# A change to a kernel

A Trainium2 kernel in Tile. Each change is traced through the code before it is run; then its result is given, and at the end why.

## The reference

~~~python
import math
import jax, jax.numpy as jnp
from jax import lax
import numpy as np
D_MODEL = 1024
BATCH = 1
SEQ = 2048
DEPTH = 1
PLE_DIM = 256
ROPE_THETA = 10000.0
RMS_EPS = 1e-6
Q_BLOCK = 128
D_MIX = D_MODEL
DIFF_WIDTH = D_MIX // 2
DIFF_HEADS = 4
DIFF_HD = DIFF_WIDTH // (2 * DIFF_HEADS)
MLA_WIDTH = D_MIX - DIFF_WIDTH
MLA_HEADS = 8
MLA_NOPE = 64
MLA_ROPE = 32
MLA_V = MLA_WIDTH // MLA_HEADS
MLA_Q_LORA = 384
MLA_KV_LORA = 128
SPLIT_SIZES = (DIFF_WIDTH, DIFF_WIDTH, DIFF_WIDTH, DIFF_WIDTH,
               MLA_Q_LORA, MLA_KV_LORA, MLA_ROPE, MLA_WIDTH)
D_IN = sum(SPLIT_SIZES)
kernel_name = "hymba_diffattn_mla_parallel_heads"
def rms_norm(x, g):
    xf = x.astype(jnp.float32)
    y = xf * lax.rsqrt(jnp.mean(xf * xf, axis=-1, keepdims=True) + RMS_EPS)
    return (y * g.astype(jnp.float32)).astype(x.dtype)
def rope(x, pos):
    d = x.shape[-1]
    inv = ROPE_THETA ** (-jnp.arange(0, d, 2, dtype=jnp.float32) / d)
    ang = pos.astype(jnp.float32)[..., None] * inv
    cos = jnp.cos(ang)[:, :, None, :]
    sin = jnp.sin(ang)[:, :, None, :]
    xf = x.astype(jnp.float32)
    x1, x2 = xf[..., : d // 2], xf[..., d // 2:]
    return jnp.concatenate([x1 * cos - x2 * sin, x2 * cos + x1 * sin], axis=-1).astype(x.dtype)
def to_blocks(t):
    b, s = t.shape[:2]
    return t.reshape(b, s // Q_BLOCK, Q_BLOCK, *t.shape[2:]).swapaxes(0, 1)
def from_blocks(t):
    nb, b, blk = t.shape[:3]
    return t.swapaxes(0, 1).reshape(b, nb * blk, *t.shape[3:])
def causal_probs(scores, start, seq):
    q_idx = start + jnp.arange(Q_BLOCK)
    k_idx = jnp.arange(seq)
    mask = k_idx[None, :] <= q_idx[:, None]
    return jax.nn.softmax(jnp.where(mask, scores, -jnp.inf), axis=-1)
def diff_attention(q, k, v, lam, pos):
    b, s, h, _, d = q.shape
    q = rope(q.reshape(b, s, 2 * h, d), pos).reshape(b, s, h, 2, d)
    k = rope(k.reshape(b, s, 2 * h, d), pos).reshape(b, s, h, 2, d)
    scale = d ** -0.5
    def block(args):
        qb, start = args
        sc = jnp.einsum('bqhmd,bkhmd->mbhqk', qb, k).astype(jnp.float32) * scale
        pr = causal_probs(sc, start, s)
        a = pr[0] - lam * pr[1]
        return jnp.einsum('bhqk,bkhe->bqhe', a.astype(v.dtype), v)
    starts = jnp.arange(s // Q_BLOCK) * Q_BLOCK
    return from_blocks(lax.map(block, (to_blocks(q), starts)))
def mla_attention(q_nope, q_rope, k_nope, k_rope, v):
    s = q_nope.shape[1]
    scale = (MLA_NOPE + MLA_ROPE) ** -0.5
    def block(args):
        qn, qr, start = args
        sc = (jnp.einsum('bqhd,bkhd->bhqk', qn, k_nope)
              + jnp.einsum('bqhr,bkr->bhqk', qr, k_rope)).astype(jnp.float32) * scale
        pr = causal_probs(sc, start, s)
        return jnp.einsum('bhqk,bkhd->bqhd', pr.astype(v.dtype), v)
    starts = jnp.arange(s // Q_BLOCK) * Q_BLOCK
    return from_blocks(lax.map(block, (to_blocks(q_nope), to_blocks(q_rope), starts)))
def setup_inputs(seed: int = 0) -> dict:
    key = jax.random.key(seed)
    ks = jax.random.split(key, 16)
    nrm = jax.random.normal
    f32 = jnp.float32
    x = nrm(ks[0], (BATCH, SEQ, D_MODEL), f32)
    p = nrm(ks[1], (DEPTH, BATCH, SEQ, PLE_DIM), f32)
    offset = jax.random.randint(ks[2], (BATCH, 1), 0, 1024, dtype=jnp.int32)
    positions = (offset + jnp.arange(SEQ, dtype=jnp.int32)[None, :]).astype(jnp.int32)
    norm_g = 1.0 + 0.02 * nrm(ks[3], (DEPTH, D_MODEL), f32)
    w_in = nrm(ks[4], (DEPTH, D_MODEL, D_IN), f32) * D_MODEL ** -0.5
    diff_lambda = 0.1 * nrm(ks[5], (DEPTH, 4, DIFF_HD), f32)
    diff_subln_g = 1.0 + 0.02 * nrm(ks[6], (DEPTH, 2 * DIFF_HD), f32)
    mla_q_norm_g = 1.0 + 0.02 * nrm(ks[7], (DEPTH, MLA_Q_LORA), f32)
    w_uq = nrm(ks[8], (DEPTH, MLA_Q_LORA, MLA_HEADS * (MLA_NOPE + MLA_ROPE)), f32) * MLA_Q_LORA ** -0.5
    mla_kv_norm_g = 1.0 + 0.02 * nrm(ks[9], (DEPTH, MLA_KV_LORA), f32)
    w_ukv = nrm(ks[10], (DEPTH, MLA_KV_LORA, MLA_HEADS * (MLA_NOPE + MLA_V)), f32) * MLA_KV_LORA ** -0.5
    w_out = nrm(ks[11], (DEPTH, D_MIX, D_MODEL), f32) * D_MIX ** -0.5
    w_ple = nrm(ks[12], (DEPTH, PLE_DIM, D_MODEL), f32) * PLE_DIM ** -0.5
    w_ple_gate = nrm(ks[13], (DEPTH, D_MODEL, D_MODEL), f32) * D_MODEL ** -0.5
    final_norm_g = 1.0 + 0.02 * nrm(ks[14], (D_MODEL,), f32)
    return {"x": x, "p": p, "positions": positions, "norm_g": norm_g, "w_in": w_in,
            "diff_lambda": diff_lambda, "diff_subln_g": diff_subln_g,
            "mla_q_norm_g": mla_q_norm_g, "w_uq": w_uq, "mla_kv_norm_g": mla_kv_norm_g,
            "w_ukv": w_ukv, "w_out": w_out, "w_ple": w_ple, "w_ple_gate": w_ple_gate,
            "final_norm_g": final_norm_g}
def reference(x, p, positions, norm_g, w_in, diff_lambda, diff_subln_g, mla_q_norm_g, w_uq,
              mla_kv_norm_g, w_ukv, w_out, w_ple, w_ple_gate, final_norm_g):
    b, s, _ = x.shape
    offsets = [int(o) for o in np.cumsum(SPLIT_SIZES)[:-1]]
    h = x
    for i in range(DEPTH):
        n = rms_norm(h, norm_g[i])
        proj = n @ w_in[i]
        dq, dk, dv, dgate, cq, ckv, kr, mgate = jnp.split(proj, offsets, axis=-1)
        lq1, lk1, lq2, lk2 = diff_lambda[i].astype(jnp.float32)
        lam_init = 0.8 - 0.6 * math.exp(-0.3 * i)
        lam = jnp.exp(jnp.sum(lq1 * lk1)) - jnp.exp(jnp.sum(lq2 * lk2)) + lam_init
        od = diff_attention(dq.reshape(b, s, DIFF_HEADS, 2, DIFF_HD),
                            dk.reshape(b, s, DIFF_HEADS, 2, DIFF_HD),
                            dv.reshape(b, s, DIFF_HEADS, 2 * DIFF_HD), lam, positions)
        od = rms_norm(od, diff_subln_g[i]) * (1.0 - lam_init)
        od = od.reshape(b, s, DIFF_WIDTH) * jax.nn.silu(dgate)
        q = (rms_norm(cq, mla_q_norm_g[i]) @ w_uq[i]).reshape(b, s, MLA_HEADS, MLA_NOPE + MLA_ROPE)
        q_nope = q[..., :MLA_NOPE]
        q_rope = rope(q[..., MLA_NOPE:], positions)
        kv = (rms_norm(ckv, mla_kv_norm_g[i]) @ w_ukv[i]).reshape(b, s, MLA_HEADS, MLA_NOPE + MLA_V)
        k_nope, v = kv[..., :MLA_NOPE], kv[..., MLA_NOPE:]
        k_rope = rope(kr[:, :, None, :], positions)[:, :, 0, :]
        om = mla_attention(q_nope, q_rope, k_nope, k_rope, v).reshape(b, s, MLA_WIDTH)
        om = om * jax.nn.silu(mgate)
        h = h + jnp.concatenate([od, om], axis=-1) @ w_out[i]
        h = h + (p[i] @ w_ple[i]) * jax.nn.sigmoid(h @ w_ple_gate[i])
    return rms_norm(h, final_norm_g)
_drawn_inputs = setup_inputs
def setup_inputs(seed=0):
    import zlib
    import numpy as np
    out = dict(_drawn_inputs(seed))
    spreads = {}
    factors = {'norm_g': 4.945,
     'diff_lambda': 3.1,
     'diff_subln_g': 8.0,
     'mla_q_norm_g': 8.0,
     'mla_kv_norm_g': 8.0,
     'final_norm_g': 2.873}
    for name, (base, spread) in spreads.items():
        noise = np.random.default_rng([zlib.crc32(name.encode()), seed]).standard_normal(out[name].shape)
        drawn = base * np.exp(spread * noise) if base else spread * noise
        out[name] = __import__('jax').numpy.asarray(drawn.astype(out[name].dtype))
    for name, factor in factors.items():
        out[name] = (out[name] * factor).astype(out[name].dtype)
    return out
~~~

## The kernel

This version passes the check below. Parts that the changes do not touch are left out, as marked.

~~~python
from contextlib import ExitStack
from functools import partial
import concourse.bass as bass
import concourse.tile as tile
from concourse import mybir
from concourse._compat import with_exitstack
F32 = mybir.dt.float32
F32R = mybir.dt.float32r
BF16 = mybir.dt.bfloat16
I32 = mybir.dt.int32
AF = mybir.ActivationFunctionType
ALU = mybir.AluOpType
AX = mybir.AxisListType
PSUM = bass.MemoryType.PSUM
DRAM = bass.MemoryType.DRAM
P = 128
S = 2048
D = 1024
KT = D // P
NB = S // P
NT = S // 512
# ... lines 22 to 28 left out
MAGIC = 12582912.0
PI_LO = 3.1415925
MARGIN = 20
RHO = 0.95
SLACK = 0.8
QB = 3
HE = 6
WN = 6
PES = 4
PEL = (3,)
SUB = 3
# ... lines 40 to 46 stand in the diff
    fa = fb = 0.0
    while i < len(a) or j < len(b):
        if j >= len(b) or (i < len(a) and fa + a[i][0] / ta <= fb + b[j][0] / tb):
            fa += a[i][0] / ta
            a[i][1]()
            i += 1
        else:
            fb += b[j][0] / tb
            b[j][1]()
            j += 1
@with_exitstack
def tile_hymba(ctx, tc, a, out):
    nc = tc.nc
    V, A, G, T = nc.vector, nc.scalar, nc.gpsimd, nc.tensor
    dram = ctx.enter_context(tc.tile_pool(name="dram", bufs=1, space=DRAM))
    def scratch(name, shape, dt=F32):
        return dram.tile(shape, dt, name=name)
    dq_s = [[scratch(f"dq_s{m}{t}", [2, 4, P, 512]) for t in range(NT)] for m in range(2)]
    dv_s = [scratch(f"dv_s{t}", [512, 512]) for t in range(NT)]
    gate_s = [scratch(f"gate_s{b}", [P, D]) for b in range(NB)]
    tab_s = [scratch(f"tab_s{t}", [2, P, 512]) for t in range(NT)]
    rr_s = scratch("rr_s", [NB, P])
    kr_s = [scratch(f"kr_s{t}", [2, 33, 512]) for t in range(NT)]
    q_s = [[scratch(f"q_s{p}{t}", [2, P, 512]) for t in range(NT)] for p in range(4)]
    k_s = [[scratch(f"k_s{p}{t}", [2, P, 512]) for t in range(NT)] for p in range(4)]
    v_s = [scratch(f"v_s{t}", [4, P, D]) for t in range(NT)]
# ... lines 73 to 78 stand in the diff
    nc.sync.dma_start(out=norm_g, in_=a["norm_g"])
    qg = const.tile([P, 3], F32, name="qg")
    kg = const.tile([P, 1], F32, name="kg")
    ident_b = const.tile([P, P], BF16, name="ident_b")
    mask_b = const.tile([P, P], BF16, name="mask_b")
    ones = const.tile([P, 1], F32, name="ones")
    V.memset(ones, 1.0)
    half = const.tile([P, NB], F32, name="half")
    V.memset(half, -0.5)
    hpi = const.tile([P, 1], F32, name="hpi")
    V.memset(hpi, TWO_PI / 4)
    r_all = const.tile([P, NB], F32, name="r_all")
    neglam = const.tile([P, 1], F32, name="neglam")
    sg = const.tile([P, P], F32, name="sg")
    def rsqrt_mean(dst, ss, n, w):
        V.tensor_scalar(dst, ss, scalar1=1.0 / n, scalar2=EPS, op0=ALU.mult, op1=ALU.add)
        G.tensor_tensor(dst, dst, half[:, :w], op=ALU.pow)
    def split_ps(hi, lo, ps):
        A.copy(hi, ps)
        V.tensor_sub(lo, ps, hi.bitcast(F32))
    xpool = ctx.enter_context(tc.tile_pool(name="xpool", bufs=6))
    KV = {}
    def load_pair(pr):
        def keys(t):
            if t == 0:
                KV[pr] = [xpool.tile([P, 2, NT, 512], F32R, name="kall", tag="big") for _ in range(2)]
            for e in range(2):
                for i in range(2):
                    x = KV[pr][e][:, i, t]
                    nc.sync.dma_start(out=x[0:64].bitcast(F32), in_=k_s[pr][t][i, 64 * e:64 * e + 64])
                    nc.sync.dma_start(out=x[64:97 - i].bitcast(F32), in_=kr_s[t][i, 0:33 - i])
        def vals(t):
            if t == 0:
                v = xpool.tile([P, NT, 4, 2, 130], F32R, name="vall", tag="vbig", bufs=2)
                KV[pr].append(v)
                G.memset(v[:, :, :, :, 128:130].bitcast(F32), 1.0)
# ... lines 115 to 118 left out
        return [lambda t=t: keys(t) for t in range(NT)], [lambda t=t: vals(t) for t in range(NT)]
    def keys_of(pr, e, c):
        return KV[pr][e][:, 0, c], KV[pr][e][:, 1, c]
    QH = {}
    QL = {}
# ... lines 124 to 126 left out
    def load_q(pr, t, tiles=None):
        for e in range(2):
            if tiles is None:
                qh, ql = (home["sb"].tile([P, 512], F32R, name=f"Q{x}", tag=f"Q{x}{e}", bufs=QB) for x in "HL")
            else:
                qh, ql = tiles[:, e, 0], tiles[:, e, 1]
# ... lines 133 to 137 left out
    def prep(pr, t):
        box = {}
        def rmax(e, j, c):
            if (e, j, c) == (e, 0, 0):
                box[e] = home["sb"].tile([P, 4, 4], F32, name="mx", tag="mx", bufs=2)
            q = QH[pr, t, e][0:96, j * P:(j + 1) * P]
            w = 512 if c < t else (j + 1) * P
            pm = home["ps"].tile([P, 512], F32, name="pm", tag=home["tag"])
# ... lines 146 to 155 left out
                m4 = home["sb"].tile([P, 4], F32, name="m4", tag="m4", bufs=2)
                V.reduce_max(m4, box[e][:, :, :t + 1], axis=AX.X)
            pm = home["ps"].tile([P, 512], F32, name="pm4", tag=home["tag"])
# ... lines 159 to 166 left out
    with ExitStack() as c1:
        first = c1.enter_context(ExitStack())
        raw = first.enter_context(tc.tile_pool(name="p1raw", bufs=3))
        tab = first.enter_context(tc.tile_pool(name="p1t", bufs=1))
        sm = first.enter_context(tc.tile_pool(name="p1s", bufs=1))
# ... lines 172 to 175 left out
        ev = c1.enter_context(tc.tile_pool(name="p1ev", bufs=7, side="right"))
        ps = c1.enter_context(tc.tile_pool(name="p1ps", bufs=5, space=PSUM))
        pst = c1.enter_context(tc.tile_pool(name="p1pst", bufs=3, space=PSUM))
# ... lines 179 to 181 left out
        def load_x(t, k):
            if k == 0:
                tg = dict(tag="big") if t < 3 else dict(tag="vbig", bufs=2)
                xh[t] = xpool.tile([P, KT, 512], F32R, name=f"xh{t}", **tg)
                xl[t] = xpool.tile([P, KT, 512], F32R, name=f"xl{t}", **tg)
            xr = (raw if t > 0 else ev).tile([P, 512], F32, name="xr", tag="raw" if t > 0 else "e")
# ... lines 188 to 205 left out
                h = wpool.tile([P, 512], F32R, name="wh", tag="wh")
                l = wpool.tile([P, 512], F32R, name="wl", tag="wl")
# ... lines 208 to 214 left out
            pt = ps.tile([P, 512], F32, name="ps")
# ... lines 216 to 230 left out
        pf = sm.tile([P, NB], F32, name="pf", bufs=1)
# ... lines 232 to 243 left out
        def tables():
# ... lines 245 to 248 left out
            ld = ev.tile([P, 4, 64], F32, name="ld", tag="e")
# ... lines 250 to 263 left out
            for c in range(S // 256):
                sl = slice(c * 256, (c + 1) * 256)
# ... lines 266 to 289 left out
        wg = load_w(1536, 512, also=0)
# ... lines 291 to 294 left out
        def gate_evac(b, pt, c0, w, g0):
            gt = ev.tile([P, 512], F32, name="gt", tag="e")
# ... lines 297 to 309 left out
        wg, wn = wn, load_w(0, 512)
# ... lines 311 to 316 left out
        for m in range(2):
            wg, wn = wn, (load_w(512, 512) if m == 0 else load_w(2560, 272))
# ... lines 319 to 324 left out
                    pt = ps.tile([P, 512], F32, name="ps")
# ... lines 326 to 344 left out
        wg, wn = wn, load_w(2832, 272)
# ... lines 346 to 358 left out
        wg, wn = wn, load_w(2048, 512)
        def k_turn(t):
            tp = pst.tile([P, 512], F32, name="tpk", tag="tp")
# ... lines 362 to 410 left out
        def turn(b):
            t, cx = b // 4, cxs[b]
            if b % 4 == 0:
                cT[t] = xpool.tile([P, 2, 4, 512], F32R, name=f"cT{t}", tag="big")
            tp = pst.tile([P, 4, P], F32, name="tpc", tag="tp")
            for j in range(4):
                T.transpose(tp[:, j], cx[:, j * P:(j + 1) * P], ident)
            o = (b % 4) * P
            split_ps(cT[t][:, 0, :, o:o + P], cT[t][:, 1, :, o:o + P], tp)
        def q_rotary(b):
            t, j = b // 4, b % 4
            pt = ps.tile([P, 512], F32, name="ps")
# ... lines 423 to 440 left out
        def q_turn(b):
            t, j, qn = b // 4, b % 4, qns.pop(b)
            tp = pst.tile([P, 2, P], F32, name="tpq", tag="tp")
            for hf in range(2):
                T.transpose(tp[:, hf], qn[:, hf * P:(hf + 1) * P], ident)
            qh = ev.tile([P, 2, P], F32R, name="qrh", tag="e")
            ql = ev.tile([P, 2, P], F32R, name="qrl", tag="e")
# ... lines 448 to 450 left out
        box = []
        pair0 = load_pair(0)
        home.update(sb=upw, ps=pst, tag="tp", row=partial(ev.tile, tag="e"))
        maxes = []
        def stage():
            if not box:
                box.append(xpool.tile([P, 4, 2, 512], F32R, name="stage", tag="big"))
            box.append(None)
            return box[0][:, len(box) % 4]
        def up(t):
            c = cT[t]
            def keys(pr):
                pk = ps.tile([P, 512], F32, name="ps")
                wh, wl = (x[:, pr * P:(pr + 1) * P] for x in uk[0])
                T.matmul(pk, lhsT=wh, rhs=c[:, 0, 3], start=True, stop=False)
                T.matmul(pk, lhsT=wh, rhs=c[:, 1, 3], start=False, stop=False)
                T.matmul(pk, lhsT=wl, rhs=c[:, 0, 3], start=False, stop=True)
                put(pk, k_s[pr][t])
            def queries(pr):
                pq = ps.tile([P, 512], F32, name="ps")
                for k in range(3):
                    wh, wl = (x[:, k, pr * P:(pr + 1) * P] for x in (uqh, uql))
# ... lines 473 to 481 left out
                pv = ps.tile([P, 512], F32, name="ps")
# ... lines 483 to 491 left out
        turned, fresh, ups = 0, [], []
        for b in range(NB + 3):
            n = min(b, NB, max(0, 2 * (b - 3)))
            if b < NB:
# ... lines 496 to 500 left out
            fresh = list(range(turned, n))
            for x in fresh:
                turn(x)
# ... lines 504 to 506 left out
            if b in (12, 16):
                pair0[0].pop(0)()
            if b == NB:
                q0 = xpool.tile([P, 2, 2, 2, 512], F32R, name="q0", tag="vbig", bufs=2)
                for t in range(2):
                    load_q(0, t, q0[:, t])
                    maxes += [f for x in prep(0, t) for _, _, f in x]
                pair0[1].pop(0)()
                pair0[1].pop(0)()
            ups = ups[n_up:] + [f for t in range(turned // 4, n // 4) for f in up(t)]
            turned = n
        for i, f in enumerate(ups):
# ... lines 519 to 521 left out
            maxes = maxes[2:]
            if len(ups) - 1 - i == 12:
                pair0[0].pop(0)()
                pair0[1].pop(0)()
            if len(ups) - 1 - i == 9:
                pair0[0].pop(0)()
        for g in maxes:
            g()
        pair0[1].pop(0)()
    heads = {}
    def load_head(h):
# ... lines 533 to 550 stand in the diff
        sb = c2.enter_context(tc.tile_pool(name="p2s", bufs=2, reuse_waits="tile"))
        ps_m = c2.enter_context(tc.tile_pool(name="p2psm", bufs=3, space=PSUM, reuse_waits="tile"))
        ps_s = c2.enter_context(tc.tile_pool(name="p2pss", bufs=3, space=PSUM, reuse_waits="tile"))
        ps_o = c2.enter_context(tc.tile_pool(name="p2pso", bufs=1, space=PSUM, reuse_waits="tile"))
        home.update(sb=sb, ps=ps_m, tag="m", row=partial(sb.tile, tag="mr", bufs=4))
        s3 = c2.enter_context(tc.tile_pool(name="p2s3", bufs=6, reuse_waits="tile"))
        waiting = []
        def defer(n, f, who):
            waiting.append([n, f, who])
        def tick():
            for x in waiting:
                x[0] -= 1
            while waiting and min(x[0] for x in waiting) <= 0:
                i = next(i for i, x in enumerate(waiting) if x[0] <= 0)
                waiting.pop(i)[1]()
        sel = wp.tile([P, 65], F32, name="sel")
        V.memset(sel[:, 0:64], 0.0)
        V.memset(sel[:, 64:65], 1.0)
        selh = wp.tile([P, 65], F32R, name="selh")
        V.tensor_copy(selh, sel)
        class Run:
# ... lines 572 to 579 left out
            def scores(self, kc):
                pr, t, e = self.pr, self.t, self.e
                qh, ql = QH[pr, t, e], QL[pr, t, e]
                pt = ps_s.tile([P, 512], F32, name="pst")
                ph = s3.tile([P, 512], F32R, name="ph", tag="ph", bufs=LAG + GAP + 2)
                c, j, o = self.where(kc)
                kh, kl = (x[:, j * P:(j + 1) * P] for x in keys_of(pr, e, c))
                T.matmul(pt[:, o:], lhsT=kh[0:97], rhs=qh[0:97, o:], start=True, stop=False)
                T.matmul(pt[:, o:], lhsT=kh[0:96], rhs=ql[0:96, o:], start=False, stop=False)
                T.matmul(pt[:, o:], lhsT=kl[0:96], rhs=qh[0:96, o:], start=False, stop=(c < t))
# ... lines 590 to 604 left out
            def error(self, kc, pt, ph, o):
                pl = s3.tile([P, 512], F32R, name="pl", tag="pl")
                self.p[kc] = ph, pl
                V.tensor_sub(pl[:, o:], pt[:, o:], ph[:, o:].bitcast(F32))
            def av(self, kc):
# ... lines 610 to 612 left out
                ph, pl = self.p.pop(kc)
                c, j, o = self.where(kc)
                vv = KV[self.pr][2][:, c, j, self.e]
# ... lines 616 to 627 left out
            def store(self):
                while any(x[2] is self for x in waiting):
# ... lines 630 to 639 left out
        def stream(runs):
            seq = [(r, kc) for r in runs for kc in range(r.n)]
            when, at = {}, -1
            first = 0
            for i, (r, kc) in enumerate(seq):
                if kc == 0:
                    first = i
                at = i + LAG if first == 0 else max(i + LAG, first + LAG + GAP + kc // 2)
                when.setdefault(at, []).append(i)
            main, start, late, i = [], [], {}, 0
            while i < len(seq) or any(x >= i for x in when) or any(x >= i for x in late):
# ... lines 651 to 656 left out
                for x in when.get(i, ()):
                    r, kc = seq[x]
                    w = 1 - r.where(kc)[2] / 512
                    main.append((0.47 * w, 0, lambda r=r, kc=kc: r.av(kc)))
                    if kc == r.n - 1:
                        main.append((0.9, 0.7, r.gather))
                        late[i + DROP] = r
                if i in late:
                    main.append((0.4, 0.6, late[i].store))
                i += 1
            assert len(late) == len(runs)
            return main, start
        steps = [(pr, t) for pr in range(4) for t in range(NT)]
        main, start = stream([Run(pr, t, e) for pr, t in steps for e in range(2)])
        side, loads = [], []
        for i, (pr, t) in enumerate(steps):
            early = start[max(0, 2 * (i - QB + 1))]
            if i > 1:
                loads.append((early, lambda pr=pr, t=t: load_q(pr, t)))
# ... lines 676 to 683 left out
        for p in reversed(range(len(main))):
            pe, dve, _ = main[p]
            slack = min(slack + RHO * pe - dve, SLACK)
            while n >= 0 and slack > 0 and start[side[n][0]] - MARGIN >= p:
                pe, dve, _ = side[n][2]
                slack += RHO * pe - dve
                place[n] = max(p, start[max(0, side[n][1])])
                n -= 1
        for n in range(1, len(side)):
            place[n] = max(place[n], place[n - 1])
        tail = load_head(0)
        a0 = start[2 * len(steps) - 2]
        todo = [(p, -1, f) for p, f in loads] + [(p, 0, x[2][2]) for p, x in zip(place, side)] + [(p, 2, x[2]) for p, x in enumerate(main)]
        todo += [(a0 + (len(main) - a0) * j // len(tail), 3, x[1]) for j, x in enumerate(tail)]
        for _, kind, f in sorted(todo, key=lambda x: x[:2]):
            f()
            if kind == 2:
# ... lines 701 to 713 stand in the diff
        s3 = c3.enter_context(tc.tile_pool(name="p3s3", bufs=3, reuse_waits="tile"))
        pp = c3.enter_context(tc.tile_pool(name="p3p", bufs=1, reuse_waits="tile"))
# ... lines 716 to 737 stand in the diff
        def step(new=()):
            for x in late:
                x[0] -= 1
            due = [x for x in late if x[0] <= 0]
            late[:] = [x for x in late if x[0] > 0] + [list(x) for x in new]
            for _, f in due:
                f()
        def block(h, b):
            tasks = []
            t, j = b // 4, b % 4
            n = (b + 1) * P
            nu = (n + 1023) // 1024
            st = {}
            def unit(m, u):
                hd = heads[h]
                if m == 0 and u == 0:
# ... lines 754 to 760 stand in the diff
                    cw = min(512, w - c * 512)
# ... lines 762 to 770 stand in the diff
                V.tensor_reduce(nm[:, m, u:u + 1], pu[:, :w], op=ALU.max, axis=AX.X, negate=True)
                if u == 1:
                    V.tensor_tensor(nm[:, m, 1:2], nm[:, m, 0:1], nm[:, m, 1:2], op=ALU.min)
                def expo():
                    A.activation(st[m][:, u * 1024:u * 1024 + w], pu[:, :w], AF.Exp, bias=nm[:, m, u:u + 1],
                                 accum_out=st["s"][:, m, u:u + 1])
                step([(1, expo)] + ([(2, combine)] if (m, u) == (1, nu - 1) else []))
            def combine():
                ssum, nm = st["s"], st["n"]
                if nu == 2:
                    f = sm.tile([P, 2], F32, name="f", tag="f", bufs=4)
                    V.tensor_sub(f, nm[:, :, 1], nm[:, :, 0])
                    A.activation(f, f, AF.Exp)
# ... lines 784 to 788 left out
                V.scalar_tensor_tensor(cc, ssum[:, 0, 0:1], rc[:, 1:2], neglam, op0=ALU.mult, op1=ALU.mult)
                if nu == 2:
                    V.tensor_mul(f[:, 1:2], f[:, 1:2], cc)
                    sl = slice(0, 1024)
                    for m in range(2):
                        G.tensor_scalar(st[m][:, sl], st[m][:, sl], scalar1=f[:, m:m + 1], scalar2=0.0, op0=ALU.mult,
                                        op1=ALU.add)
                    G.tensor_add(st[0][:, sl], st[0][:, sl], st[1][:, sl])
                sl = slice((nu - 1) * 1024, n)
                V.scalar_tensor_tensor(st[0][:, sl], st[1][:, sl], cc, st[0][:, sl], op0=ALU.mult, op1=ALU.add)
                probs[h, b] = st[0], rc[:, 0:1]
# ... lines 800 to 805 stand in the diff
            st = {}
            nk = 2 * g + 2
            def turn(u):
                if u == 0:
                    st["po"] = ps_o.tile([P, 256], F32, name="pod")
                    st["p"] = [probs[h, 2 * g + j] for j in range(2)]
                tp = ps_t.tile([P, 2, 256], F32, name="tpa", tag="tpa")
                ah = s3.tile([P, 2, 256], F32, name="ah", tag="ah")
                st[u] = ah
                for i in range(2):
                    kc = 2 * u + i
                    for j in range(2):
                        if kc <= 2 * g + j:
                            T.transpose(tp[:, i, j * P:(j + 1) * P], st["p"][j][0][:, kc * P:(kc + 1) * P], ident)
                if u < g:
                    A.copy(ah, tp)
                else:
                    A.copy(ah[:, 0], tp[:, 0])
                    A.copy(ah[:, 1, P:], tp[:, 1, P:])
# ... lines 825 to 835 stand in the diff
                s4 = sb.tile([P, 2], F32, name="s4", tag="s4")
                junk = sb.tile([P, P], F32, name="junkd", tag="junkd", bufs=1)
                for j in range(2):
                    T.transpose(pz[:, j * P:(j + 1) * P], ot[:, j * P:(j + 1) * P], ident)
                zo = sb.tile([P, 256], F32, name="zo", tag="otd", bufs=1)
                A.copy(zo, pz)
                for j in range(2):
                    A.activation(junk, zo[:, j * P:(j + 1) * P], AF.Square, scale=st["p"][j][1], accum_out=s4[:, j:j + 1])
                def scale():
                    zt = sb.tile([P, 2, P], F32, name="ztd", tag="ztd", bufs=1)
                    for j in range(2):
                        V.tensor_mul(s4[:, j:j + 1], s4[:, j:j + 1], st["p"][j][1])
                        V.scalar_tensor_tensor(zt[:, j], zo[:, j * P:(j + 1) * P], s4[:, j:j + 1], sg, op0=ALU.mult,
                                               op1=ALU.mult)
                    nc.sync.dma_start(out=zd_s[g][:, h * P:(h + 1) * P].rearrange("(j p) d -> p j d", p=P), in_=zt)
                ends[:] = [lambda: rsqrt_mean(s4, s4, P, 2), scale]
            for u in range(g + 2):
                if u <= g:
                    tasks.append((0.45, lambda u=u: turn(u)))
                if u > 0:
# ... lines 856 to 886 stand in the diff
        rg = c4.enter_context(tc.tile_pool(name="p4g", bufs=2, reuse_waits="tile"))
        sb = c4.enter_context(tc.tile_pool(name="p4s", bufs=2, reuse_waits="tile"))
        rp = c4.enter_context(tc.tile_pool(name="p4r", bufs=1, reuse_waits="tile"))
# ... lines 890 to 907 stand in the diff
                for sl in (slice(0, 512), slice(512, 1024)):
                    nc.sync.dma_start(out=wr[:, sl], in_=src[k * P:(k + 1) * P, sl])
                    A.copy(hi[k][:, sl], wr[:, sl])
# ... lines 911 to 918 stand in the diff
                    T.transpose(tp[:, j], src[:, k * P:(k + 1) * P], ident)
                split_ps(hi[:, g * 4:g * 4 + 4], lo[:, g * 4:g * 4 + 4], tp)
            return hi, lo
        def product(pt, xh_, xl_, wh, wl, kts, nc_=2):
            for c in range(nc_):
                sl = slice(c * D // nc_, (c + 1) * D // nc_)
                for k in range(kts):
                    T.matmul(pt[:, sl], lhsT=xh_[:, k], rhs=wh[k][:, sl], start=(k == 0), stop=False)
                    T.matmul(pt[:, sl], lhsT=xh_[:, k], rhs=wl[k][:, sl], start=False, stop=False)
                    T.matmul(pt[:, sl], lhsT=xl_[:, k], rhs=wh[k][:, sl], start=False, stop=(k == kts - 1))
        st = {}
        def load_mix(b):
# ... lines 931 to 965 stand in the diff
            product(p2, hh, hl, *wg, KT, parts)
            sg4 = rg.tile([P, D], F32, name="sg4", tag="sg4")
            s4 = sb.tile([P, 4], F32, name="s44", tag="s44")
# ... lines 969 to 975 stand in the diff
                V.tensor_add(s4[:, 0:2], s4[:, 0:2], s4[:, 2:4])
            V.tensor_add(s4[:, 0:1], s4[:, 0:1], s4[:, 1:2])
            rsqrt_mean(s4[:, 0:1], s4[:, 0:1], D, 1)
            for c in range(parts // 2):
                sl = slice(c * 2 * D // parts, (c + 1) * 2 * D // parts)
                V.scalar_tensor_tensor(sg4[:, sl], xr[:, sl], s4[:, 0:1], fg[:, sl], op0=ALU.mult, op1=ALU.mult)
                nc.sync.dma_start(out=out[b * P:(b + 1) * P, sl], in_=sg4[:, sl])
def kernel(x, p, positions, norm_g, w_in, diff_lambda, diff_subln_g, mla_q_norm_g, w_uq,
           mla_kv_norm_g, w_ukv, w_out, w_ple, w_ple_gate, final_norm_g):
    import numpy as np
# ... lines 986 to 994 left out
    arrays = {
        "x": x2,
        "xT": x2.T,
        "pT": np.asarray(p)[0, 0].T,
        "pos_row": pos,
        "pos_col": pos.reshape(NB, P).T,
        "norm_g": np.asarray(norm_g)[0].reshape(KT, P).T,
# ... lines 1002 to 1008 left out
        "w_out": np.asarray(w_out)[0],
        "w_ple": np.asarray(w_ple)[0],
# ... lines 1011 to 1026 left out
~~~

## The check

Each version is built for the chip and then run in the instruction-level simulator with its race detector on. The run must end, and the outputs must be finite and agree with the reference within bounds. A version can fail by a data race, a semaphore race, a deadlock, NaN or inf, wrong values, a read of memory that it has not written, or a refusal by the build. The simulator fills memory that was never written with NaN and refuses most reads of bytes that still belong to an earlier tile. Tile gives a tile its slot at its first write; tiles of one tag take their slots in the order in which the code first writes them, while other ready work may be reordered; a deadlock over slots is found when the kernel is built. The race detector takes semaphore waits and drains, with what follows from them, as order. Queue order serves between TensorE's matmuls and transposes, except in the row-tile case below; on another engine it does not order a compute instruction's write after an earlier compute instruction's read, whatever the distance. It also counts as data races, when nothing orders them, two engines on one PSUM bank and 32-partition quadrant, reads included; two matmuls from different row tiles of one tiling mode into one bank and quadrant; and two Pool instructions in which different Q7 cores both read or both write the same 16 partitions, the cores being counted from each operand's start partition. A wait on an engine's compute instruction covers its earlier compute instructions. Most reads of SBUF or PSUM bytes last written under another tensor's name are refused, padding included.

## Change 1, to the kernel above

~~~diff
--- before.py
+++ after.py
@@ -40,7 +40,12 @@
 LAG = 3
 GAP = 2
 DROP = 3
+TAIL_D = 0.15
 TAIL = 2
+def merged(a, b):
+    out = []
+    merge(*([(x[0], lambda x=x: out.append(x)) for x in y] for y in (a, b)))
+    return out
 def merge(a, b):
     ta, tb = sum(c for c, _ in a) or 1, sum(c for c, _ in b) or 1
     i = j = 0
@@ -73,6 +78,8 @@
     qr_s = [scratch(f"qr_s{t}", [2, 2, P, 512]) for t in range(NT)]
     zd_s = [scratch(f"zd_s{g}", [256, 512]) for g in range(NB // 2)]
     zm_s = [scratch(f"zm_s{t}", [512, 512]) for t in range(NT)]
+    h_s = [scratch(f"h_s{b}", [P, D]) for b in range(NB)]
+    ple_s = [scratch(f"ple_s{b}", [P, D]) for b in range(NB)]
     const = ctx.enter_context(tc.tile_pool(name="const", bufs=1))
     ident = const.tile([P, P], F32, name="ident")
     norm_g = const.tile([P, KT], F32, name="norm_g")
@@ -533,18 +540,28 @@
         ts = list(range(NT)) if h % 2 == 0 else list(reversed(range(NT)))
         hd = heads[h] = {}
         def begin():
-            for t in ts:
-                tg = dict(tag="vbig", bufs=2) if h % 2 == 1 and t >= 2 else dict(tag="big")
-                hd[t] = xpool.tile([P, 7, 512], F32R, name="hd", **tg)
-        def one(t, m, i):
-            for j in range(2 + i * 2):
-                nc.sync.dma_start(out=hd[t][64 * (j % 2):64 * (j % 2) + 64, 3 * m + i + j // 2].bitcast(F32),
-                                  in_=dq_s[i][t][j // 2 if i == 1 else j, h, m * 64:(m + 1) * 64, :])
+            for i in range(2):
+                x = xpool.tile([P, 8, 512], F32R, name="hd", tag="big")
+                for t in (2 * i, 2 * i + 1):
+                    hd[t] = x[:, 3 * (t % 2):3 * (t % 2) + 3]
+                hd["q", i] = x[:, 6:8].rearrange("p a s -> p (a s)").rearrange("p (m i s) -> p m i s", m=2, i=2)
+        def keys(t, i):
+            nc.sync.dma_start(out=hd[t][64 * i:64 * i + 64, 0:2].bitcast(F32),
+                              in_=dq_s[1][t][i, h].rearrange("(m p) s -> p m s", p=64))
         def val(t):
-            nc.sync.dma_start(out=hd[t][:, 6].bitcast(F32).rearrange("p (j d) -> p j d", d=P),
+            nc.sync.dma_start(out=hd[t][:, 2].bitcast(F32).rearrange("p (j d) -> p j d", d=P),
                               in_=dv_s[t][:, h * P:(h + 1) * P].rearrange("(j p) d -> p j d", p=P))
-        tasks = [(0, begin)] + [(0.5, lambda t=t, m=m, i=i: one(t, m, i)) for m in range(2) for i in range(2) for t in ts]
+        tasks = [(0, begin)] + [(0.2, lambda g=g: load_dq(h, g)) for g in groups(h)[:2]]
+        tasks += [(0.5, lambda t=t, i=i: keys(t, i)) for t in ts for i in range(2)]
         return tasks + [(0.1, lambda t=t: val(t)) for t in ts]
+    def groups(h):
+        return list(range(NB // 2)) if h % 2 == 0 else list(reversed(range(NB // 2)))
+    def load_dq(h, g):
+        q, t, o = heads[h]["q", g % 2], g // 2, g % 2 * 256
+        for i in range(2):
+            for r in range(2):
+                nc.sync.dma_start(out=q[64 * r:64 * r + 64, :, i].bitcast(F32),
+                                  in_=dq_s[0][t][i, h, :, o:o + 256].rearrange("(m p) s -> p m s", p=64))
     SC_M = 96.0 ** -0.5
     with ExitStack() as c2:
         wp = c2.enter_context(tc.tile_pool(name="p2k", bufs=1, reuse_waits="tile"))
@@ -701,13 +718,12 @@
                 tick()
         while waiting:
             tick()
-    def mix(b, zg, gt):
-        t, o = b // 4, (b % 4) * P
-        nc.sync.dma_start(out=zg[:, 0:512], in_=zd_s[b // 2][b % 2 * P:(b % 2 + 1) * P, :])
-        nc.sync.dma_start(out=zg[:, 512:1024], in_=zm_s[t][o:o + P, :])
-        nc.sync.dma_start(out=gt, in_=gate_s[b])
-        for g in range(2):
-            G.tensor_mul(zg[:, g * 512:(g + 1) * 512], zg[:, g * 512:(g + 1) * 512], gt[:, g * 512:(g + 1) * 512])
+    def mix(zg, gt, src, b, c):
+        nc.sync.dma_start(out=zg, in_=src)
+        nc.sync.dma_start(out=gt, in_=gate_s[b][:, c * 512:(c + 1) * 512])
+        G.tensor_mul(zg, zg, gt)
+    def zd_of(b):
+        return zd_s[b // 2][b % 2 * P:(b % 2 + 1) * P, :]
     with ExitStack() as c3:
         sm = c3.enter_context(tc.tile_pool(name="p3m", bufs=4, reuse_waits="tile"))
         sb = c3.enter_context(tc.tile_pool(name="p3s", bufs=2, reuse_waits="tile"))
@@ -716,22 +732,68 @@
         ps_s = c3.enter_context(tc.tile_pool(name="p3pss", bufs=2, space=PSUM, reuse_waits="tile"))
         ps_t = c3.enter_context(tc.tile_pool(name="p3pst", bufs=2, space=PSUM, reuse_waits="tile"))
         ps_o = c3.enter_context(tc.tile_pool(name="p3pso", bufs=1, space=PSUM, reuse_waits="tile"))
+        ps_f = c3.enter_context(tc.tile_pool(name="p3psf", bufs=1, space=PSUM, reuse_waits="tile"))
         nc.sync.dma_start(out=sg, in_=a["subln_g"].partition_broadcast(P))
         V.tensor_scalar_mul(sg, sg, 1.0 - LAM_INIT)
         wt = {}
-        def load_out():
-            tasks = []
-            def piece(n):
-                k, c = n // 4, n % 4
-                if n % 8 == 0:
-                    wt[k // 2] = xpool.tile([P, 2, 2, D], F32R, name="wo", tag="big")
-                w = wt[k // 2]
+        def load_split_w(name, src, k0, kts, tg):
+            def piece(k, c):
+                if k % 2 == 0 and c == 0 and (name, k // 2) not in wt:
+                    wt[name, k // 2] = xpool.tile([P, 2, 2, D], F32R, name=name, **tg)
+                w = wt[name, k // 2]
                 sl = slice(c * 256, (c + 1) * 256)
                 ws = sb.tile([P, 256], F32, name="ws", tag="ws", bufs=3)
-                nc.sync.dma_start(out=ws, in_=a["w_out"][k * P:(k + 1) * P, sl])
+                nc.sync.dma_start(out=ws, in_=src[(k0 + k) * P:(k0 + k + 1) * P, sl])
                 A.copy(w[:, k % 2, 0, sl], ws)
                 V.tensor_sub(w[:, k % 2, 1, sl], ws, w[:, k % 2, 0, sl].bitcast(F32))
-            return [(0.3, lambda n=n: piece(n)) for n in range(4 * KT)]
+            return [lambda k=k, c=c: piece(k, c) for k in range(kts) for c in range(4)]
+        def part(name, kts):
+            return [[wt[name, k // 2][:, k % 2, i] for k in range(kts)] for i in range(2)]
+        def side_work(wk, wz, b):
+            tasks = []
+            xr, pe, zm, gt = wk[:, 0:1024], wk[:, 1024:2048], wk[:, 2048:2560], wk[:, 2560:3072]
+            pr = wk[:, 3072:3328].rearrange("p (k s) -> p k s", s=P)
+            zh, zl, ph, pl = (wz[:, o:n].rearrange("p (k s) -> p k s", s=P)
+                              for o, n in ((0, 512), (512, 1024), (1024, 1280), (1280, 1536)))
+            box = {}
+            def load():
+                nc.sync.dma_start(out=xr, in_=a["x"][b * P:(b + 1) * P, :])
+                mix(zm, gt, zm_s[b // 4][b % 4 * P:(b % 4 + 1) * P, :], b, 1)
+            def turn():
+                tp = ps_t.tile([P, 4, P], F32, name="tpf", tag="tpa")
+                for k in range(4):
+                    T.transpose(tp[:, k], zm[:, k * P:(k + 1) * P], ident)
+                split_ps(zh, zl, tp)
+            def load_p():
+                nc.sync.dma_start(out=pr, in_=a["pT"][:, b * P:(b + 1) * P].rearrange("(k p) s -> p k s", p=P))
+            def split_p():
+                G.tensor_copy(ph, pr)
+                G.tensor_sub(pl, pr, ph.bitcast(F32))
+            def mul(name, xs, kts, c, n0, n1, end):
+                wh, wl = part(name, kts)
+                sl = slice(c * 512, (c + 1) * 512)
+                steps = [(x, w[k]) for k in range(kts) for x, w in ((xs[0][:, k], wh), (xs[0][:, k], wl), (xs[1][:, k], wh))]
+                if n0 == 0:
+                    box[0] = ps_f.tile([P, 512], F32, name="pf")
+                for n in range(n0, n1):
+                    T.matmul(box[0], lhsT=steps[n][0], rhs=steps[n][1][:, sl], start=(n == 0), stop=(n == len(steps) - 1))
+                if n1 == len(steps):
+                    end(sl)
+            def add(sl):
+                V.tensor_add(xr[:, sl], box[0], xr[:, sl])
+                if sl.start:
+                    nc.sync.dma_start(out=h_s[b], in_=xr)
+            def keep(sl):
+                A.copy(pe[:, sl], box[0])
+                if sl.start:
+                    nc.sync.dma_start(out=ple_s[b], in_=pe)
+            tasks += [(1.5, load), (0, load_p), (0.7, turn)]
+            for c in range(2):
+                tasks += [(0.94, lambda c=c, n=n: mul("wm", (zh, zl), 4, c, n, n + 4, add)) for n in (0, 4, 8)]
+            tasks.insert(-1, (0, split_p))
+            for c in range(2):
+                tasks += [(0.7, lambda c=c, n=n: mul("wp", (ph, pl), 2, c, n, n + 3, keep)) for n in (0, 3)]
+            return tasks
         probs = {}
         late = []
         ends = []
@@ -754,7 +816,7 @@
                     st["s"] = sm.tile([P, 2, 2], F32, name="ssum", tag="ssum", bufs=4)
                     st["n"] = sm.tile([P, 2, 2], F32, name="nm", tag="nm", bufs=4)
                 if u == 0:
-                    st[m] = pp.tile([P, S], F32, name="pb", tag=f"pb{m}", bufs=(6 if m == 0 else 2))
+                    st[m] = pp.tile([P, S], F32, name="pb", tag=f"pb{m}", bufs=(5 if m == 0 else 2))
                 pu = ps_s.tile([P, 1024], F32, name="pu")
                 w = min(1024, n - u * 1024)
                 for c in range((w + 511) // 512):
@@ -762,9 +824,9 @@
                     kc = 2 * u + c
                     last = kc == t
                     o = pu[:, c * 512:c * 512 + cw]
-                    q = hd[t][:, 3 * m, j * P:(j + 1) * P]
-                    T.matmul(o, lhsT=q, rhs=hd[kc][:, 3 * m + 1, :cw], start=True, stop=False)
-                    T.matmul(o, lhsT=q, rhs=hd[kc][:, 3 * m + 2, :cw], start=False, stop=not last)
+                    qh, ql = (hd["q", b // 2 % 2][:, m, i, b % 2 * P:(b % 2 + 1) * P] for i in range(2))
+                    T.matmul(o, lhsT=qh, rhs=hd[kc][:, m, :cw], start=True, stop=False)
+                    T.matmul(o, lhsT=ql, rhs=hd[kc][:, m, :cw], start=False, stop=not last)
                     if last:
                         T.matmul(o[:, cw - P:cw], lhsT=ident_b, rhs=mask_b, start=False, stop=True)
                 nm = st["n"]
@@ -800,6 +862,10 @@
             for u, m in ((u, m) for u in range(nu) for m in range(2)):
                 w = min(1024, n - u * 1024)
                 tasks.append((w / 512 * 0.45 + 0.1, lambda m=m, u=u: unit(m, u)))
+            order = groups(h)
+            at = 2 + order.index(b // 2)
+            if b % 2 == 1 and at < len(order):
+                tasks.append((0, lambda: load_dq(h, order[at])))
             return tasks
         def weigh(h, g):
             tasks = []
@@ -825,11 +891,13 @@
             def mul(u):
                 for i in range(2):
                     kc = 2 * u + i
-                    vv = heads[h][kc // 4][:, 6, (kc % 4) * P:(kc % 4 + 1) * P].bitcast(F32)
+                    vv = heads[h][kc // 4][:, 2, (kc % 4) * P:(kc % 4 + 1) * P].bitcast(F32)
                     o = P if kc == nk - 1 else 0
                     T.matmul(st["po"][:, o:], lhsT=vv, rhs=st[u][:, i, o:], start=(kc == 0),
                              stop=(kc == nk - 1))
             def finish():
+                while ends:
+                    ends.pop(0)()
                 ot = sb.tile([P, 256], F32, name="otd", tag="otd", bufs=1)
                 A.copy(ot, st["po"])
                 pz = ps_t.tile([P, 2, 256], F32, name="pzd", tag="tpa")[:, 0]
@@ -856,31 +924,45 @@
                     tasks.append((0.86, lambda u=u: mul(u - 1)))
             tasks.append((0.1, finish))
             return tasks
-        order = [(h, g if h % 2 == 0 else NB // 2 - 1 - g) for h in range(4) for g in range(NB // 2)]
+        order = [(h, g) for h in range(4) for g in groups(h)]
         blocks = [(h, 2 * g + j) for h, g in order for j in range(2)]
         LEAD = 3
-        for x in blocks[:LEAD]:
-            merge(block(*x), [])
-        pending, wload = [], load_out()
+        def finish_late():
+            while late:
+                step()
+        def next_end():
+            if ends:
+                ends.pop(0)()
+        def last_mix():
+            box["mixed"] = xpool.tile([P, 2, 512], F32, name="mixed", tag="vbig", bufs=2)
+            mix(box["mixed"][:, 0], box["mixed"][:, 1], zd_of(NB - 1), NB - 1, 0)
+        box = {}
+        main = [x for y in blocks[:LEAD] for x in block(*y)]
+        pending = load_head(1)
+        pending.pop(0)[1]()
+        wt["wp", 0] = xpool.tile([P, 2, 2, D], F32R, name="wp", tag="big")
+        wk = xpool.tile([P, 4096], F32, name="wk", tag="big")
+        wz = pp.tile([P, 1536], F32R, name="wz")
         for i, (h, g) in enumerate(order):
-            if i % 8 == 0 and h < 3:
+            if i % 8 == 0 and 0 < h < 3:
                 pending = load_head(h + 1)
-            if h == 3:
-                pending, wload = pending + wload[:WN], wload[WN:]
             n = -(-len(pending) // max(1, HE - i % 8)) if h < 3 else len(pending)
             ld, pending = pending[:n], pending[n:]
             nxt = [x for y in blocks[LEAD + 2 * i:LEAD + 2 * i + 2] for x in block(*y)]
-            while not nxt and late:
-                step()
-            for n, f in zip((2, 4), ends):
-                nxt.insert(n, (0, f))
+            if not nxt:
+                main.append((0, finish_late))
+            for n in (2, 4):
+                nxt.insert(n, (0, next_end))
             if i == len(order) - 2:
-                mixed = xpool.tile([P, 2, D], F32, name="mixed", tag="vbig", bufs=2)
-                mix(NB - 1, mixed[:, 0], mixed[:, 1])
-            both = []
-            merge([(c, lambda x=(c, f): both.append(x)) for c, f in weigh(h, g)],
-                  [(c, lambda x=(c, f): both.append(x)) for c, f in ld])
-            merge(both, nxt)
+                main.append((0, last_mix))
+            main += merged(merged(weigh(h, g), ld), nxt)
+        fill = [(0.3, f) for f in load_split_w("wm", a["w_out"], 4, 4, dict(tag="vbig", bufs=2))]
+        fill += [(0.3, f) for f in load_split_w("wp", a["w_ple"], 0, 2, {})]
+        fill += [x for b in range(NB) for x in side_work(wk, wz, b)]
+        wd = load_split_w("wd", a["w_out"], 0, 4, dict(tag="big"))
+        rest = sum(c for c, _ in fill) * TAIL_D / (1 - TAIL_D)
+        fill += [(rest / len(wd), f) for f in wd]
+        merge(main, fill)
         for f in ends:
             f()
     with ExitStack() as c4:
@@ -890,18 +972,14 @@
         wp = c4.enter_context(tc.tile_pool(name="p4w", bufs=1, reuse_waits="tile"))
         ps = c4.enter_context(tc.tile_pool(name="p4ps", bufs=3, space=PSUM, reuse_waits="tile"))
         pst = c4.enter_context(tc.tile_pool(name="p4pst", bufs=2, space=PSUM, reuse_waits="tile"))
-        wo = [[wt[k // 2][:, k % 2, i] for k in range(KT)] for i in range(2)]
-        turned = xpool.tile([P, 2, KT, P], F32R, name="turned", tag="vbig", bufs=2)
-        wg, wl = [[], []], [[], []]
+        wo, mixed = part("wd", 4), box["mixed"]
+        turned = xpool.tile([P, 2, 4, P], F32R, name="turned", tag="vbig", bufs=2)
+        wg = [[], []]
         for k in range(KT):
             if k % 2 == 0:
-                tg = dict(tag="vbig", bufs=2) if k >= 4 else dict(tag="big")
-                w = xpool.tile([P, 2, 2, D], F32R, name="wg", **tg)
+                w = xpool.tile([P, 2, 2, D], F32R, name="wg", tag="big")
             for i in range(2):
                 wg[i].append(w[:, k % 2, i])
-        for i in range(2):
-            for k in range(2):
-                wl[i].append(wp.tile([P, D], F32R, name=f"wl{i}{k}"))
         def load_split(hi, lo, src, kts):
             for k in range(kts):
                 wr = rg.tile([P, D], F32, name="wr4", tag="sg4")
@@ -911,8 +989,9 @@
                     V.tensor_sub(lo[k][:, sl], wr[:, sl], hi[k][:, sl].bitcast(F32))
         fg = wp.tile([P, D], F32, name="fg")
         def transpose_split(src, nm, bufs, to=None):
-            hi, lo = to or [rp.tile([P, KT, P], F32R, name=nm + x, tag=nm + x, bufs=bufs) for x in "hl"]
-            for g in range(2):
+            n = src.shape[-1] // 512
+            hi, lo = to or [rp.tile([P, 4 * n, P], F32R, name=nm + x, tag=nm + x, bufs=bufs) for x in "hl"]
+            for g in range(n):
                 tp = pst.tile([P, 4, P], F32, name="tp4", tag="tp4")
                 for j in range(4):
                     k = g * 4 + j
@@ -931,35 +1010,28 @@
             if b == NB - 1:
                 zg = mixed[:, 0]
             else:
-                zg = sb.tile([P, D], F32, name="zg", tag="zg")
-                mix(b, zg, sb.tile([P, D], F32, name="gt4", tag="gt4", bufs=1))
+                zg = sb.tile([P, 512], F32, name="zg", tag="zg")
+                mix(zg, sb.tile([P, 512], F32, name="gt4", tag="gt4", bufs=1), zd_of(b), b, 0)
             xr = sb.tile([P, D], F32, name="xr4", tag="xr4")
-            nc.sync.dma_start(out=xr, in_=a["x"][b * P:(b + 1) * P, :])
-            pr = sb.tile([P, 2, P], F32, name="pr4", tag="pr4", bufs=1)
-            nc.sync.dma_start(out=pr, in_=a["pT"][:, b * P:(b + 1) * P].rearrange("(k p) s -> p k s", p=P))
-            ph = rp.tile([P, 2, P], F32R, name="ph4", tag="ph4")
-            pl = rp.tile([P, 2, P], F32R, name="pl4", tag="pl4")
-            V.tensor_copy(ph, pr)
-            V.tensor_sub(pl, pr, ph.bitcast(F32))
-            st[b] = zg, xr, ph, pl
+            nc.sync.dma_start(out=xr, in_=h_s[b])
+            pe = sb.tile([P, D], F32, name="pe4", tag="pe4")
+            nc.sync.dma_start(out=pe, in_=ple_s[b])
+            st[b] = zg, xr, pe
         zh, zl = transpose_split(mixed[:, 0], "zt4", 2, (turned[:, 0], turned[:, 1]))
         load_mix(NB - 1)
-        load_split(*wl, a["w_ple"], 2)
         load_split(*wg, a["w_gate"], KT)
         nc.sync.dma_start(out=fg, in_=a["final_g"].partition_broadcast(P))
         for b in reversed(range(NB)):
-            zg, xr, ph, pl = st.pop(b)
+            zg, xr, pe = st.pop(b)
             if b > 0:
                 load_mix(b - 1)
             p1 = ps.tile([P, D], F32, name="p1", tag="p4")
-            product(p1, zh, zl, *wo, KT)
+            product(p1, zh, zl, *wo, 4)
             for c in range(2):
                 sl = slice(c * 512, (c + 1) * 512)
                 V.tensor_add(xr[:, sl], p1[:, sl], xr[:, sl])
             if b > 0:
                 zh, zl = transpose_split(st[b - 1][0], "zt4", 2)
-            p3 = ps.tile([P, D], F32, name="p3", tag="p4")
-            product(p3, ph, pl, *wl, 2)
             hh, hl = transpose_split(xr, "ht4", 1)
             p2 = ps.tile([P, D], F32, name="p2", tag="p4")
             parts = 2 if b > 0 else 4
@@ -969,7 +1041,7 @@
             for c in range(parts):
                 sl = slice(c * D // parts, (c + 1) * D // parts)
                 A.activation(sg4[:, sl], p2[:, sl], AF.Sigmoid)
-                V.tensor_mul(sg4[:, sl], p3[:, sl], sg4[:, sl])
+                V.tensor_mul(sg4[:, sl], pe[:, sl], sg4[:, sl])
                 V.tensor_add(xr[:, sl], xr[:, sl], sg4[:, sl])
                 A.activation(sg4[:, sl], xr[:, sl], AF.Square, accum_out=s4[:, c:c + 1])
             if parts == 4:
~~~

### Trace

1. Hunks in order.
 - `TAIL_D` and `merged`: Python ordering only.
 - `h_s`, `ple_s`: new DRAM tiles.
 - `load_head`: two `[P, 8, 512]` tiles in tag "big" replace four `[P, 7, 512]`; new `keys`, `load_dq`, `groups`.
 - `mix`: half-width.
 - `ps_f`: one more PSUM pool. `load_split_w`, `part` and `side_work` use tags "ws", "tpa", "big", "vbig".
 - `pb0`: 6 to 5 bufs. New q/k slices in `unit`; `load_dq` at the end of odd blocks; value slice index 6 becomes 2.
 - `finish` drains `ends`. The loop now builds `main`, then `merge(main, fill)`.
 - Phase 4: `wd` only, `turned [P,2,4,P]`, all of `wg` in "big", `h_s`/`ple_s` loads.

2. Python names. `merged` collects `(cost, f)` pairs, so nested calls keep the shape `merge` expects. `box = {}` in c3 rebinds the `box = []` that `stage` closes over, but every `stage` call lies in c1. `side_work` has its own `box`. `groups` and `load_dq` are defined before `load_head(0)` is called. All resolve.

3. Score algebra. Before, q was [hi; lo] over the 128 rows against [kh; kh], then [kl; kl]. Now `keys(t, i)` puts k part i at rows 64i, giving [kh; kl], and `load_dq` writes q part i at both halves. qh·[kh;kl] + ql·[kh;kl] is the same four-term sum. Shapes: destination `hd[t][64*i:64*i+64, 0:2]` is [64,2,512] and the source `(m p) s -> p m s` is [64,2,512]. For q, `x[:, 6:8]` is 1024 elements = 2·2·256. Block b=13: g=6, t=3, o=0, columns 128:256, which is (13%4)·128. All rows and both m are written, so nothing unwritten is read.

4. Is a q buffer overwritten too early? For h=0, b=1 gives at=2, so group 2 loads into parity 0 after every unit of blocks 0 and 1 has been issued. For h=1 (reversed), b=15 loads group 5 into parity 1, which group 7 used. The last group has at=9, which is not < 8. The overwrite follows its readers in code and Tile adds the WAR wait.

5. "big" slots (6). At c3's start: head 0 holds 2, head 1 takes 2, `wp` 1, `wk` 1; pairs 2 and 3 have finished reading. `load_head(2)` runs at i=8, after `weigh(0,7)` at i=7, so it takes head 0's two. Head 3 at i=16 takes head 1's. `wd` (2 tiles) comes after all of `side_work` in `fill`, so `wk` and `wp` have seen their last reader even if head 2 had not. `wg` then wants 4: six minus `wd`'s 2 leaves 4, all done by c4. No tile waits on a later reader.

6. Are the loads on time? `HE - i % 8` empties `pending` by i%8=5. Head 1's first block is index 16, reached at i=6 (blocks 15, 16); head 2's is 32, at i=14. Loads precede both.

7. "vbig" (2). `wm` takes both. `mixed` is created by `last_mix` at i=30. Does `wm` still have readers after that? Main costs: per head, weigh is about 48 and blocks about 35, roughly 348 in total with loads. What remains at i=30 is `weigh` for g=1 and g=0 plus one block, near 1–2%. `side_work` ends at fraction 0.85 of `fill`. So `wm`'s last matmul precedes `mixed`, and `turned` gets the other slot.

8. `pb0` with 5 bufs. During step i, blocks 2i to 2i+4 are live: exactly five. Block 2i+5 writes in step i+1, after all of `weigh(i)`'s transposes. `finish` uses only `st["p"][j][1]`, not the probabilities. The fit is exact and the order holds.

9. `ends` and "otd" (bufs=1). A new `ot` needs `zo` of the previous `finish` released, and its last reader is `scale`. `while ends: ends.pop(0)()` comes ahead of `ot`, so `scale` is always earlier in code. At i=31 `nxt` holds only two zero-cost `next_end`; `merge` picks them first, `finish` sets new ends, and the final loop runs them.

10. PSUM. `ps_s` 2×[P,1024] is 4 banks, `ps_t` 2, `ps_o` 1, `ps_f` 1: eight, the count the Trainium skill's PSUM page gives. `pf` has its own bank, so its open accumulation group, split over three tasks, cannot lose its written-bits to another group's clear. `tpf` is taken, filled and evacuated inside one `turn`, so sharing "tpa" leaves no cyclic wait. `tensor_add(xr, box[0], xr)` has a single PSUM input, and Tile serializes the bank between engines.

11. `side_work`, b=0. `load` writes `wk` columns 0:1024, 2048:2560, 2560:3072; `load_p` writes 3072:3328; `keep` writes 1024:2048 before the `ple_s` store. `wm` runs n = 0,4,8 over 12 steps; `wp` runs 0,3 over 6. `start` and `stop` land at n=0 and at the last. `tasks.insert(-1, ...)` places `split_p` ahead of the last `wm` task, hence before `wp`'s first use of `ph`. `wt["wp", 0]` exists beforehand and its 8 pieces run before the first `side_work`. At b=1 the `xr` load overwrites bytes the `h_s[0]` store reads: same tile, so Tile waits.

12. Pool legality. `G.tensor_copy(ph, pr)`, `G.tensor_sub` and `G.tensor_mul` touch SBUF only, as the Trainium skill's PSUM page demands. All start at partition 0, so each Q7 core stays on its own partitions. The skill does not say anything about a float32r output on GpSimd; the operand is 4 bytes wide.

13. Space. `pp` loses 8 KiB and gains `wz` at 6 KiB. `hd` at 16384 bytes equals the largest earlier "big" tile. Phase 4 drops `wl` (16 KiB) and halves `zg`, `gt4` and `zt4`, gaining 8 KiB for `pe4`. No growth.

14. Values in phase 4. `h_s` = x + om·W_out[512:], `p1` adds od·W_out[:512]; `pe` replaces `p3`. `transpose_split` takes n=1 for 512 columns and 2 for `xr`. Loads are two deep (`xr4`, `pe4` for b and b−1), which matches bufs=2. `zd_s[7]` is finished for all heads near i=25, before `last_mix` at i=30. Arithmetic matches the reference.

15. Weighing. No step left a fault open. The riskiest new access is the slot rotation of "big" and "vbig" under the merged order; it closes by `fill` being sequential (`wd` after `side_work`) and `last_mix` being at i=30. Remaining doubt lies in the Pool float32r split and the omitted lines. The forecast is a pass.

Verdict before the run: it passes the check (chance of passing: 87 in 100).

### Result

The version passed the check. It also gave the right result on a Trainium2 chip.

## Why change 1 passed

A near version produced NaN or inf:

~~~text
NonfiniteError: zd_s2_136 has 16384 nan elements, 25%
~~~

From that version to this one:

~~~diff
--- before.py
+++ after.py
@@ -897,4 +897,6 @@
                              stop=(kc == nk - 1))
             def finish():
+                while ends:
+                    ends.pop(0)()
                 ot = sb.tile([P, 256], F32, name="otd", tag="otd", bufs=1)
                 A.copy(ot, st["po"])
~~~

The weak place is the handover of `ends`. The old loop inserted the saved functions themselves (`for n, f in zip((2, 4), ends)`). Now `next_end` looks in `ends` only when it runs, and each `finish` replaces the contents with `ends[:] = [...]`. Whatever has not run by then is lost, including the `scale` that stores to `zd_s[g]`.

Step i=30 is where this happens. `nxt` holds only block 63: two units of 0.325, so both `next_end` land behind them. `weigh(3, 1)` costs 2·0.45 + 2·0.86 + 0.1 = 2.72. Its `finish` reaches fraction 1. `merge` gives ties to the first list (`<=`), so `finish` comes before the second unit and both `next_end`s unless rounding lifts its sum above 1, in which case all three would come first; the lost store in the near run shows that it did come first. The entries still waiting there belong to order[29] = (3, 2).

The near run agrees. `zd_s2_136` is `zd_s[2]`, and 16384 = 128·128 is 25% of 65536, the 128×512 that `zd_of(b)` reads: one head's columns, by this order likely head 3's. They were never written, so they hold NaN.

`while ends: ends.pop(0)()` at the head of `finish` runs `rsqrt_mean` and `scale` before the replacement. The rule comes from the code; the NaN fill comes from the check's text.

The trace in hindsight. Step 9 decided it: it quotes the draining loop and rightly says `scale` then comes earlier in code. It gives only the single "otd" slot as the reason. It does not see that `ends[:] =` would drop a store, nor run the merge at i=30, so the real risk was closed by the right line for a side reason. Step 15 names slot rotation as the riskiest place instead. Its doubts on the Pool float32r split and the omitted lines are settled for this version by the simulator and chip runs. Step 2's claim on `stage` calls rests on left-out lines. No step states a falsehood.

To carry over. When deferred work moves from captured functions to a shared list that is popped at run time, run the cost merge by hand for the shortest last steps, ties included, and check that the list is emptied before it is replaced.
